# A change to a kernel

A Trainium2 kernel in raw Bass. Each change is traced through the code before it is run; then its result is given, and at the end why.

## The inputs

From the reference program:

~~~python
D_MODEL = 1024
BATCH = 1
SEQ = 512
DEPTH = 2
N_MIXERS = 2
N_GDN_LAYERS = (DEPTH + 1) // 2
N_DIFF_LAYERS = DEPTH // 2
GDN_HEADS = 8
GDN_DK = 128
GDN_DV = 128
GDN_QK = GDN_HEADS * GDN_DK
GDN_V = GDN_HEADS * GDN_DV
GDN_CONV = 4
GDN_CHUNK = 64
GDN_IN = 2 * GDN_QK + 2 * GDN_V + 2 * GDN_HEADS
DIFF_HEADS = 8
DIFF_HD = D_MODEL // (2 * DIFF_HEADS)
DIFF_IN = 3 * D_MODEL
DIFF_Q_BLOCK = 128
ROPE_THETA = 10000.0
FFN_HIDDEN = 2816
FFN_CONV = 3
DEEPNORM_ALPHA = (2.0 * DEPTH) ** 0.25
DEEPNORM_BETA = (8.0 * DEPTH) ** -0.25
LN_EPS = 1e-5
RMS_EPS = 1e-6
kernel_name = "hybrid_gdn_diffattn_convffn_deepnorm"
_drawn_inputs = setup_inputs
def setup_inputs(seed: int = 0) -> dict:
    key = jax.random.key(seed)
    ks = jax.random.split(key, 24)
    f32 = jnp.float32
    nrm = lambda k, shape, s: jax.random.normal(k, shape, f32) * s
    x = jax.random.normal(ks[0], (BATCH, SEQ, D_MODEL), f32)
    offset = jax.random.randint(ks[1], (BATCH, 1), 0, 4096, dtype=jnp.int32)
    positions = offset + jnp.arange(SEQ, dtype=jnp.int32)[None, :]
    ng, nd = N_GDN_LAYERS, N_DIFF_LAYERS
    conv_ch = 2 * GDN_QK + GDN_V
    dt = jnp.exp(jax.random.uniform(ks[2], (ng, GDN_HEADS), f32, math.log(1e-3), math.log(1e-1)))
    return {
        "x": x,
        "positions": positions,
        "gdn_w_in": nrm(ks[3], (ng, D_MODEL, GDN_IN), D_MODEL ** -0.5),
        "gdn_conv_w": nrm(ks[4], (ng, GDN_CONV, conv_ch), GDN_CONV ** -0.5),
        "gdn_a_log": jnp.log(jax.random.uniform(ks[5], (ng, GDN_HEADS), f32, 1.0, 16.0)),
        "gdn_dt_bias": dt + jnp.log(-jnp.expm1(-dt)),
        "gdn_norm_w": 1.0 + nrm(ks[6], (ng, GDN_DV), 0.02),
        "gdn_w_out": nrm(ks[7], (ng, GDN_V, D_MODEL), GDN_V ** -0.5 * DEEPNORM_BETA),
        "diff_w_in": nrm(ks[8], (nd, D_MODEL, DIFF_IN), D_MODEL ** -0.5),
        "diff_lam_q1": nrm(ks[9], (nd, DIFF_HD), 0.1),
        "diff_lam_k1": nrm(ks[10], (nd, DIFF_HD), 0.1),
        "diff_lam_q2": nrm(ks[11], (nd, DIFF_HD), 0.1),
        "diff_lam_k2": nrm(ks[12], (nd, DIFF_HD), 0.1),
        "diff_subln_w": 1.0 + nrm(ks[13], (nd, 2 * DIFF_HD), 0.02),
        "diff_w_out": nrm(ks[14], (nd, D_MODEL, D_MODEL), D_MODEL ** -0.5 * DEEPNORM_BETA),
        "ffn_w_up": nrm(ks[15], (DEPTH, D_MODEL, 2 * FFN_HIDDEN), D_MODEL ** -0.5),
        "ffn_conv_w": nrm(ks[16], (DEPTH, FFN_CONV, 2 * FFN_HIDDEN), FFN_CONV ** -0.5),
        "ffn_conv_b": nrm(ks[17], (DEPTH, 2 * FFN_HIDDEN), 0.01),
        "ffn_w_down": nrm(ks[18], (DEPTH, FFN_HIDDEN, D_MODEL), FFN_HIDDEN ** -0.5 * DEEPNORM_BETA),
        "ln_mix_g": 1.0 + nrm(ks[19], (DEPTH, D_MODEL), 0.02),
        "ln_mix_b": nrm(ks[20], (DEPTH, D_MODEL), 0.01),
        "ln_ffn_g": 1.0 + nrm(ks[21], (DEPTH, D_MODEL), 0.02),
        "ln_ffn_b": nrm(ks[22], (DEPTH, D_MODEL), 0.01),
    }
def setup_inputs(seed=0):
    import zlib
    import numpy as np
    out = dict(_drawn_inputs(seed))
    spreads = {}
    factors = {'gdn_norm_w': 24.165,
     'diff_lam_q1': 34.724,
     'diff_lam_k1': 50.096,
     'diff_lam_k2': 33.04,
     'diff_subln_w': 24.876,
     'ffn_conv_b': 8.0,
     'ln_mix_b': 3.1,
     'ln_ffn_b': 3.054,
     'diff_lam_q2': 8.0}
    for name, (base, spread) in spreads.items():
        noise = np.random.default_rng([zlib.crc32(name.encode()), seed]).standard_normal(out[name].shape)
        drawn = base * np.exp(spread * noise) if base else spread * noise
        out[name] = __import__('jax').numpy.asarray(drawn.astype(out[name].dtype))
    for name, factor in factors.items():
        out[name] = (out[name] * factor).astype(out[name].dtype)
    return out
~~~

## The kernel

This version passes the check below. Parts that the changes do not touch are left out, as marked.

~~~python
from contextlib import ExitStack
import itertools
import math
import numpy as np
import concourse.bass as bass
from concourse import mybir
F32 = mybir.dt.float32
F32R = mybir.dt.float32r
BF16 = mybir.dt.bfloat16
I32 = mybir.dt.int32
ALU = mybir.AluOpType
ACT = mybir.ActivationFunctionType
AX = mybir.AxisListType
ds = bass.ds
P = 128
T = 512
NT = T // P
D = 1024
KT = D // P
HEADS = 8
# ... lines 21 to 28 left out
F32_MAX = float(np.finfo(np.float32).max)
ROOT_MAX = 1.8446e19
SMALL = 2.0 ** -8
LAM_INIT = 0.8 - 0.6 * math.exp(-0.3)
# ... lines 33 to 39 stand in the diff
            (14, 1, 4), (15, 0, 5), (15, 1, 5)]
HELD = WS
OUT_BANKS = [[(0, 1), (2, 3), (4, 6), (5, 7)], [(0, 1), (2, 3), (4, 5), (6, 7)], [(0, 1), (4, 5), (6, 7), (2, 3)],
             [(0, 1), (2, 3), (4, 5), (6, 7)]]
TURN_BANKS = [OUT_BANKS[1], OUT_BANKS[0], OUT_BANKS[1], OUT_BANKS[2]]
UP_BANKS = [(0, 1, 2, 3), (0, 1, 4, 5)]
POOL_TB = 2
C_GDN_IN = 0
C_GDN_OUT = C_GDN_IN + 4 * HEADS
# ... lines 49 to 56 left out
T_GDN_IN = 0
T_UP = [T_GDN_IN + 4 * HEADS, 0]
T_QK = T_UP[0] + 2 * JT
T_UP[1] = T_QK + 2 * HEADS
# ... lines 61 to 72 stand in the diff
ID, ID_N = numbered(["q1", "q2", "k1", "k2", "v1", "v2", "q norm", "k norm"])
TWO_PI = 2.0 * math.pi
def two_pi_parts():
    rest, parts = TWO_PI, []
# ... lines 77 to 83 left out
def build(nc, a):
    ctx = ExitStack()
    with ctx:
        def sb(name, shape, dt=F32):
            return ctx.enter_context(nc.sbuf_tensor(name, shape, dt))
        def sem(name):
            return ctx.enter_context(nc.semaphore(name))
# ... lines 91 to 100 left out
        scr = sb("scr", [P, 2, T])
        vec = sb("vec", [P, 5, P])
        cos = sb("cos", [P, T])
        sin = sb("sin", [P, T])
# ... lines 105 to 112 stand in the diff
        ident_16 = sb("ident_16", [P, P], BF16)
        causal_16 = sb("causal_16", [P, P], BF16)
        beta = sb("beta", [P, NT, HEADS])
# ... lines 116 to 149 left out
        qT, kT, vT, gT = ([place("y", 4 * e + i, f"{n}T{e}", [P, T]) for e in BOTH] for i, n in enumerate("qkvg"))
# ... lines 151 to 155 left out
        PB, ROW, KD, ER, DT, DD, LT, TM, TT, RW, RV, QD = (pair(n, i) for i, n in enumerate(
            ["PB", "ROW", "KD", "ER", "DT", "DD", "LT", "TM", "TT", "RW", "RV", "QD"]))
        WN, AT, LM = ROW, DT, DD
# ... lines 159 to 185 left out
        bank = [ctx.enter_context(nc.psum_tensor(f"bank{i}", [P, T], F32)) for i in range(8)]
        def X(e, i):
            return bank[2 + 3 * e + i]
        raw_loaded = [sem(f"raw_loaded{i}") for i in range(RAW)]
        hi_ready, lo_ready, chunk_done = sem("hi_ready"), sem("lo_ready"), sem("chunk_done")
        bank_read = [sem("bank_read0"), sem("bank_read1")]
# ... lines 192 to 199 stand in the diff
        vec_turned, vec_ready = sem("vec_turned"), sem("vec_ready")
        ab_psum, ab_dve, ab_act = sem("ab_psum"), sem("ab_dve"), sem("ab_act")
        rope_dve, rope_act = sem("rope_dve"), sem("rope_act")
        lam_dve, lam_act = sem("lam_dve"), sem("lam_act")
        in_act, in_dve, in_sums = sem("in_act"), sem("in_dve"), sem("in_sums")
        d_pe, d_dve, d_act, d_pool = sem("d_pe"), sem("d_dve"), sem("d_act"), sem("d_pool")
        tb_done, ln_act, ln_dve, ln_pool = sem("tb_done"), sem("ln_act"), sem("ln_dve"), sem("ln_pool")
        f_act, f_dve = sem("f_act"), sem("f_dve")
        v_psum, v_out = sem("v_psum"), sem("v_out")
        wab_act, wab_dve, abT_act = sem("wab_act"), sem("wab_dve"), sem("abT_act")
        t_pe, t_dve, t_act, v_head = sem("t_pe"), sem("t_dve"), sem("t_act"), sem("v_head")
        rot_pe, rope_pool, rope_head = sem("rot_pe"), sem("rope_pool"), sem("rope_head")
# ... lines 212 to 232 left out
        rows_dram = nc.dram_tensor("decay_rows", (HEADS, T), F32, kind="Internal").ap()
# ... lines 234 to 237 left out
        def split_hi(act, base, it, r):
            s = (base + r) % WS
            act.wait_ge(raw_loaded[(base + r) % RAW], 16 * ((base + r) // RAW + WS // RAW * it + 1))
            if not (isinstance(it, int) and base + WS * it + r < WS):
                act.wait_ge(chunk_done, base + WS * it + r - WS + 1)
            nc.scalar.activation(w_hi[:, s, :], raw[:, (base + r) % RAW, :], ACT.Copy).then_inc(hi_ready, 1)
        def split_lo(dve, base, it, r):
            s = (base + r) % WS
            dve.wait_ge(hi_ready, base + WS * it + r + 1)
            nc.vector.tensor_tensor(w_lo[:, s, :], raw[:, (base + r) % RAW, :], w_hi[:, s, :].bitcast(F32),
                                    ALU.subtract).then_inc(lo_ready, 1)
# ... lines 249 to 252 left out
        def hold_lo(dve, c):
            dve.wait_ge(hi_ready, c + 1)
            hi, lo = chunk_at(c)
            nc.vector.tensor_tensor(lo[:, :], raw[:, c % RAW, :], hi[:, :].bitcast(F32),
                                    ALU.subtract).then_inc(lo_ready, 1)
# ... lines 258 to 265 left out
        def _(sp):
# ... lines 267 to 313 left out
            def load_gb(i):
# ... lines 315 to 318 left out
                for j in range(2):
                    sp.dma_start(gb[:, j, :], a[names[j]][i // 2].partition_broadcast(P)).then_inc(gb_loaded, 16)
            def load_row(h):
                if h == 0:
                    sp.wait_ge(rows_stored, 16 * NT)
# ... lines 324 to 330 stand in the diff
            sp.wait_ge(ab_act, 8)
            for n in range(NT):
                sp.dma_start(rows_dram[:, n * P:(n + 1) * P], gcol_t[n * HEADS:(n + 1) * HEADS, :]).then_inc(rows_stored, 16)
# ... lines 334 to 373 left out
        def _(pool):
            m = [0]
            def made(ins):
                m[0] += 1
                ins.then_inc(masks_ready, 1)
                pool.wait_ge(masks_ready, m[0])
            def select(view, op, fill, base, pattern, cm):
                made(nc.gpsimd.affine_select(out=view, in_=view, compare_op=op, fill=fill, base=base,
                                             pattern=pattern, channel_multiplier=cm))
# ... lines 383 to 386 left out
            made(nc.gpsimd.memset(ones[:, :], 1.0))
            made(nc.gpsimd.memset(upto[:, :], 1.0))
            select(upto[:, :], ALU.is_ge, 0.0, 0, [[1, P]], -1)
            made(nc.gpsimd.memset(after[:, :], 1.0))
            select(after[:, :], ALU.is_gt, 0.0, 0, [[-1, P]], 1)
            made(nc.gpsimd.memset(from_mid[:, :], 0.0))
            made(nc.gpsimd.memset(from_mid[P // 2:, :], 1.0))
# ... lines 394 to 408 stand in the diff
            select(ident_16[:, :], ALU.not_equal, 1.0, 0, [[-1, P]], 1)
            made(nc.gpsimd.memset(swap[:, :], 0.0))
            v = swap[:, :].rearrange("p (b h j) -> p b h j", b=2, h=2)
            select(v[:, :, 0, :], ALU.not_equal, -1.0, -32, [[-64, 2], [-1, 32]], 1)
            select(v[:, :, 1, :], ALU.not_equal, 1.0, 0, [[-64, 2], [-1, 32]], 1)
            assert m[0] == N_MASKS
            def rep(mask):
                return mask.unsqueeze(1).to_broadcast([P, NT, P])
            pool.wait_ge(ab_dve, AB_DVE)
            pool.wait_ge(vec_ready, 5)
            pool.wait_ge(rope_dve, ROPE_DVE)
            pool.wait_ge(rope_act, 2)
            pool.wait_ge(lam_dve, LAM_DVE)
# ... lines 422 to 428 stand in the diff
                    pool.wait_ge(in_dve, 1 + ID_N * h + ID["q norm"])
                    nc.gpsimd.tensor_tensor(QD[e][:, :, :], qT[e][:, :].rearrange("p (n t) -> p n t", n=NT),
                                            ER[e][:, :, :], ALU.mult).then_inc(d_pool, 1)
# ... lines 432 to 443 stand in the diff
                    if tb == 0:
                        pool.wait_ge(gb_loaded, 32 * (i + 1))
                    pool.wait_ge(ln_dve, LN_N * i + LN["n", tb])
                    nc.gpsimd.tensor_tensor(y, y, gb[:, 0, :], ALU.mult).then_inc(ln_pool, 1)
                    pool.wait_ge(ln_pool, LP_N * i + LP["g", tb])
                    nc.gpsimd.tensor_tensor(y, y, gb[:, 1, :], ALU.add).then_inc(ln_pool, 1)
# ... lines 450 to 470 left out
        def _(act):
            def hi(j, tb):
# ... lines 473 to 514 left out
            def tap(h, r):
                act.wait_ge(chunk_done, 4 * h + r + 1)
                act.wait_ge(in_act, 1 + IA_N * h + (IA["q silu"] if r == 3 else 0))
                nc.scalar.activation(scr[:, r % 2, :], bank[r % 2][:, :], ACT.Copy,
                                     scale=gcw(3, (r - 1) * 8 + h)).then_inc(in_act, 1)
            def silu(h, e, r):
# ... lines 521 to 523 left out
                if r < 3:
                    act.wait_ge(in_act, 1 + IA_N * h + IA["qk"[r - 1] + " silu"])
                    nc.scalar.activation(sq_qk[r - 1][:, :], dst[:, :], ACT.Square).then_inc(in_act, 1)
            def norm_ln(h, e, i):
                act.wait_ge(in_sums, 2 * h + i + 1)
                nc.scalar.activation(sq_qk[i][:, :], X(e, i)[:, :], ACT.Ln, bias=bias_rms).then_inc(in_act, 1)
            def norm_exp(h, i):
                act.wait_ge(in_act, 1 + IA_N * h + IA["qk"[i] + " ln"])
                nc.scalar.activation(sq_qk[i][:, :], sq_qk[i][:, :], ACT.Exp, scale=-0.5).then_inc(in_act, 1)
            def step(h, e, more):
                def v3(b):
                    return b[:, :].rearrange("p (n t) -> p n t", n=NT)
# ... lines 536 to 542 stand in the diff
                                                   bias=col[:, n, ds(h, 1)], scale=sign)
                    ins.then_inc(d_act, 1)
                for dst, key in ((DD, "DDr"), (DT, "DTr")):
                    act.wait_ge(d_act, 1 + h * ACT_N + ACT_AT[key])
                    nc.scalar.activation(dst[e][:, :, :], dst[e][:, :, :], ACT.Exp, scale=-1.0).then_inc(d_act, 1)
                for n in range(NT):
                    ins = nc.scalar.activation(ER[e][:, n, :], ROW[e][:, n, :], ACT.Exp, bias=gmid[:, n, ds(h, 1)])
                ins.then_inc(d_act, 1)
# ... lines 551 to 568 stand in the diff
                nc.scalar.activation(WN[e][:, :, :], v3(X(e, 0)), ACT.Copy, scale=-1.0).then_inc(d_act, 1)
                if more:
                    silu(h + 1, 1 - e, 2)
                for n in range(1, NT):
                    pe(f"v{n}")
                    nc.scalar.activation(S_V[e][:, 1, :], X(e, 1)[:, n * P:(n + 1) * P], ACT.Copy).then_inc(d_act, 1)
                    if more and n < 3:
                        norm_ln(h + 1, 1 - e, n - 1)
                pe("o")
# ... lines 578 to 584 stand in the diff
                nc.scalar.activation(rms, X(e, 0)[:, :], ACT.Ln, bias=bias_rms).then_inc(d_act, 1)
                if more:
                    norm_exp(h + 1, 0)
                    norm_exp(h + 1, 1)
                act.wait_ge(d_act, 1 + h * ACT_N + ACT_AT["ln"])
                nc.scalar.activation(rms, rms, ACT.Exp, scale=-0.5).then_inc(d_act, 1)
            split_hi(act, C_GDN_IN, 0, 3)
            act.wait_ge(ab_psum, 7)
            nc.scalar.activation(gcol_t[0:NT * HEADS, :], bank[2][0:NT * HEADS, 192:192 + P], ACT.Copy).then_inc(ab_act, 1)
            tap(0, 1)
            silu(0, 0, 1)
            split_hi(act, C_GDN_IN, 0, 4)
            tap(0, 2)
            silu(0, 0, 2)
# ... lines 599 to 604 stand in the diff
            act.wait_ge(ab_dve, AB_DVE)
            with act.Fori(0, PAIRS - 1) as it:
                for e in BOTH:
                    step(2 * it + e, e, True)
# ... lines 609 to 694 left out
            def step(it, r):
                h = 2 * it + r
                more = not (isinstance(h, int) and h == HEADS - 1)
# ... lines 698 to 757 left out
        def _(dve):
# ... lines 759 to 766 left out
            def lo(j, tb):
# ... lines 768 to 784 left out
            def table(t, shift, k):
# ... lines 786 to 790 left out
                for i, part in enumerate(two_pi_parts()):
                    dve.wait_ge(rope_dve, k + 2 + i)
                    nc.vector.scalar_tensor_tensor(t[:, :], turns[:, :], -part, src[:, :], ALU.mult,
                                                   ALU.add).then_inc(rope_dve, 1)
                    src = t
                dve.wait_ge(rope_dve, k + 6)
                nc.vector.tensor_scalar(t[:, :], t[:, :], shift * TWO_PI, 3.1415925, ALU.add, ALU.min).then_inc(rope_dve, 1)
# ... lines 798 to 800 left out
            split_lo(dve, 0, 0, 2)
            table(cos, 0.25, 10)
            for i in range(5):
# ... lines 804 to 809 stand in the diff
            dve.wait_ge(ab_dve, 1)
            a_in, z = ab[:, 0, :, 0:HEADS], ab[:, 1, :, 0:HEADS]
            row = heads_row[:, 1, :].unsqueeze(1).to_broadcast([P, NT, HEADS])
            nc.vector.tensor_tensor(a_in, a_in, row, ALU.add).then_inc(ab_dve, 1)
            dve.wait_ge(ab_dve, 2)
            nc.vector.scalar_tensor_tensor(z, a_in, -1.0, a_in, ALU.mult, ALU.max).then_inc(ab_dve, 1)
# ... lines 816 to 820 left out
            nc.vector.reciprocal(beta[:, :, :], ab[:, 1, :, HEADS:]).then_inc(ab_dve, 1)
# ... lines 822 to 834 left out
            for i in range(2):
                ins = nc.vector.tensor_tensor(lamp[:, i, :], lamv[:, 2 * i, :], lamv[:, 2 * i + 1, :], ALU.mult)
# ... lines 837 to 845 left out
            def tap(h, r, j):
                i, acc, sh = r - 1, scr[:, r % 2, :], j + 1
                name = "qkv"[i]
                if j == 0:
                    dve.wait_ge(in_act, 1 + IA_N * h + IA[name + " tap"])
                else:
                    dve.wait_ge(in_dve, 1 + ID_N * h + ID[f"{name}{j}"])
                ins = nc.vector.scalar_tensor_tensor(acc[:, sh:T], bank[r % 2][:, 0:T - sh], gcw(3 - sh, i * 8 + h),
                                                     acc[:, sh:T], ALU.mult, ALU.add)
                ins.then_inc(in_dve if j < 2 else bank_read[r % 2], 1)
            def norms(h, e):
                for i, name in enumerate("qk"):
                    dve.wait_ge(in_act, 1 + IA_N * h + IA[name + " exp"])
# ... lines 859 to 864 stand in the diff
                def own(name):
                    dve.wait_ge(d_dve, D_DVE0 + h * DVE_N + DVE_AT[name])
                def act(name):
                    dve.wait_ge(d_act, 1 + h * ACT_N + ACT_AT[name])
                def v3(b):
                    return b[:, :].rearrange("p (n t) -> p n t", n=NT)
                def rep(mask):
                    return mask.unsqueeze(1).to_broadcast([P, NT, P])
                def bc(t):
                    return t[:, :, ds(h, 1)].to_broadcast([P, NT, P])
                def masked(i):
                    pe(f"P{LEVELS[i]}")
                    nc.vector.tensor_tensor(PB[e][:, :, :], v3(X(e, 0)), rep(level[:, i + 1, :]),
                                            ALU.mult).then_inc(d_dve, 1)
                def added(i):
                    s = LEVELS[i]
                    if i < len(LEVELS) - 1:
                        pe(f"T{s}")
                        old = halves(TM[e][:, :, :].rearrange("p n t -> p (n t)"), s, 0)
                        nc.vector.tensor_tensor(old, halves(X(e, 1)[:, :], s, 0), old, ALU.add).then_inc(d_dve, 1)
                    pe(f"TT{s}")
                    old = halves(TT[e][:, :, :].rearrange("p n t -> p (n t)"), s, 1)
                    nc.vector.tensor_tensor(old, halves(X(e, 2)[:, :], s, 1), old, ALU.add).then_inc(d_dve, 1)
                pe("kk")
                act("DD")
# ... lines 890 to 936 stand in the diff
                    for j in range(3):
                        tap(h + 1, 2, j)
                for n in range(NT - 1):
                    pe(f"S{n}")
# ... lines 941 to 952 stand in the diff
                out, slot = TM[e][:, :, :].rearrange("p n t -> p (n t)"), ds(h, 1)
                u = u_hi[:, slot, :].rearrange("p a t -> p (a t)")
                dve.wait_ge(d_act, 1 + h * ACT_N + ACT_AT["rms"])
                nc.vector.tensor_tensor(TM[e][:, :, :], v3(X(e, 2)), LT[e][:, :, :], ALU.mult).then_inc(d_dve, 1)
                own("o1")
                nc.vector.scalar_tensor_tensor(out, out, gdn_nw, gT[e][:, :], ALU.mult, ALU.mult).then_inc(d_dve, 1)
                own("og")
                nc.vector.tensor_copy(u, out).then_inc(d_dve, 1)
                own("hi")
                nc.vector.tensor_tensor(u_lo[:, slot, :].rearrange("p a t -> p (a t)"), out, u.bitcast(F32),
                                        ALU.subtract).then_inc(d_dve, 1)
            split_lo(dve, C_GDN_IN, 0, 3)
            for j in range(3):
                tap(0, 1, j)
            split_lo(dve, C_GDN_IN, 0, 4)
            for j in range(3):
                tap(0, 2, j)
# ... lines 970 to 976 stand in the diff
            step(HEADS - 2, 0, True)
            step(HEADS - 1, 1, False)
            def stats(i, tb):
                def own(*key):
                    dve.wait_ge(ln_dve, LN_N * i + LN[key if len(key) > 1 else key[0]])
                for half in range(2):
# ... lines 983 to 985 left out
                    nc.vector.scalar_tensor_tensor(z, z, ALPHA, psum, ALU.mult,
                                                   ALU.add).then_inc(ln_dve, 1)
# ... lines 988 to 1104 left out
            def scaled_out(h):
                n_own(h, "flag")
                for qb in range(NT):
                    block_o = att_o[:, qb * P:(qb + 1) * P]
                    ins = nc.vector.tensor_scalar(block_o, block_o, att_rms[:, 1, qb:qb + 1], None, ALU.mult)
# ... lines 1110 to 1116 left out
            def step(it, r):
                h = 2 * it + r
                first = isinstance(h, int) and h == 0
                more = not (isinstance(h, int) and h == HEADS - 1)
                def own(*key):
                    dve.wait_ge(t_dve, 1 + h * TD_N + TD[key])
# ... lines 1123 to 1186 left out
        def _(pe):
            def turn(j, tb):
                for half in range(2):
                    for q in range(4):
                        k = 4 * half + q
                        ins = nc.tensor.transpose(bank[TURN_BANKS[j][tb][half]][:, q * P:(q + 1) * P],
# ... lines 1193 to 1204 left out
            def unit(i, tb, k, c, K, hi, lo, held, done):
                pe.wait_ge(lo_ready, c + 1)
                tok, (high, low) = slice(tb * P, (tb + 1) * P), chunk_at(c)
                for half in range(2):
                    out, cols = bank[OUT_BANKS[i][tb][half]][:, :], slice(half * T, (half + 1) * T)
                    nc.tensor.matmul(out, hi[:, k, tok], high[:, cols], start=(k == 0), stop=False)
                    nc.tensor.matmul(out, hi[:, k, tok], low[:, cols], start=False, stop=False)
                    ins = nc.tensor.matmul(out, lo[:, k, tok], high[:, cols], start=False, stop=(k == K - 1))
# ... lines 1213 to 1216 left out
            def block_products(b, s, k, last, cols=slice(0, T)):
                hi, lo = (w[:, s, k * P:(k + 1) * P] for w in (w_hi, w_lo))
# ... lines 1219 to 1221 left out
                ins = nc.tensor.matmul(out, lo, x_hi[:, k, cols], start=False, stop=last)
# ... lines 1223 to 1236 left out
            def step(h, e, more):
                def dve(name):
                    pe.wait_ge(d_dve, D_DVE0 + h * DVE_N + DVE_AT[name])
                def act(name):
                    pe.wait_ge(d_act, 1 + h * ACT_N + ACT_AT[name])
                def pool(name):
                    pe.wait_ge(d_pool, 1 + h * POOL_N + POOL_AT[name])
                def fill(p0, p1):
                    if more:
                        project(h + 1, p0, p1)
                    else:
                        for q in range(p0 * 2 * GDN_AHEAD // (4 * KT), p1 * 2 * GDN_AHEAD // (4 * KT)):
                            if q == 0:
# ... lines 1250 to 1257 stand in the diff
                def four(i, lhsT, rhs, turn=False):
                    for n in range(NT):
                        out = X(e, i)[:, n * P:(n + 1) * P]
                        if turn:
                            ins = nc.tensor.transpose(out, lhsT(n), ident[:, :])
                        else:
                            ins = nc.tensor.matmul(out, lhsT(n), rhs(n), start=True, stop=True)
                    ins.then_inc(d_pe, 1)
                def part(i, lhsT, rhs, s, h):
                    for n in range(NT):
                        c = slice(n * P, (n + 1) * P)
                        ins = nc.tensor.matmul(halves(X(e, i)[:, c], s, h), lhsT[e][:, n, :], halves(rhs[e][:, n, :], s, h),
                                               start=True, stop=True)
                    ins.then_inc(d_pe, 1)
                def at(t):
                    return lambda n: t[e][:, n, :]
# ... lines 1274 to 1293 stand in the diff
                        dve("T0")
# ... lines 1295 to 1313 stand in the diff
                dve(f"TT{LEVELS[-1]}")
                S, V = S_V[e][:, 0, :], S_V[e][:, 1, :]
                for n in range(NT):
                    c = slice(n * P, (n + 1) * P)
                    ins = nc.tensor.matmul(X(e, 1)[:, c], TT[e][:, n, :], RV[e][:, n, :], start=True, stop=(n == 0))
                    if n > 0:
                        dve(f"S{n - 1}")
                        ins = nc.tensor.matmul(X(e, 1)[:, c], WN[e][:, n, :], S, start=False, stop=True)
                    ins.then_inc(d_pe, 1)
# ... lines 1323 to 1354 left out
            for k in range(KT):
                nc.tensor.matmul(bank[2][:, :], wab_hi[:, k, :], x_hi[:, k, :], start=(k == 0), stop=False)
                nc.tensor.matmul(bank[2][:, :], wab_hi[:, k, :], x_lo[:, k, :], start=False, stop=False)
                ins = nc.tensor.matmul(bank[2][:, :], wab_lo[:, k, :], x_hi[:, k, :], start=False, stop=(k == KT - 1))
# ... lines 1359 to 1364 left out
            for i in range(NT):
                ins = nc.tensor.transpose(bank[2][:, 16 * i:16 * i + 16], abT[0:16, i * P:(i + 1) * P],
# ... lines 1367 to 1476 left out
            def turned_out(h):
                pe.wait_ge(n_dve, ND_N * h + ND["o"])
                for qb in range(NT):
                    c = slice(qb * P, (qb + 1) * P)
                    ins = nc.tensor.transpose(bank[3][:, c], att_o[:, c], ident[:, :])
                ins.then_inc(n_pe, 1)
            def step(it, r):
                h = 2 * it + r
                last = isinstance(h, int) and h == HEADS - 1
                def dve(*key):
                    pe.wait_ge(t_dve, 1 + h * TD_N + TD[key])
                def act(*key):
                    pe.wait_ge(t_act, 1 + h * TA_N + TA[key])
                def fill(p0, p1):
                    if last:
                        for q in range(len(ATT_FILL)):
                            if p0 <= ATT_FILL[q][0] < p1:
                                if q == 0:
                                    pe.wait_ge(bank_read[0], T_UP[1] // 2 + 1)
                                    pe.wait_ge(bank_read[1], T_UP[1] // 2 + 1)
                                if ATT_FILL[q][1:] == (1, 0):
                                    act("exp", 2, 1)
                                mixer_unit(1, *ATT_FILL[q][1:])
                    else:
                        project_qk(h + 1, (r + 1) % 2, p0, p1)
# ... lines 1502 to 1512 left out
                def turn(qb):
# ... lines 1514 to 1516 left out
                    for kb_ in range(qb + 1):
                        c = slice(kb_ * P, (kb_ + 1) * P)
                        ins = nc.tensor.transpose(bank[2][:, c], Pm[qb % 2][:, c], ident[:, :])
                    ins.then_inc(t_pe, 1)
                def values(qb):
                    act("PT", qb)
                    for kb_ in range(qb + 1):
                        ins = nc.tensor.matmul(bank[3][:, qb * P:(qb + 1) * P], PTs[qb % 2][:, kb_ * P:(kb_ + 1) * P],
# ... lines 1525 to 1527 left out
                first = isinstance(h, int) and h == 0
# ... lines 1529 to 1586 left out
TD, TD_N = numbered([*highest(0), *mixed(0), *highest(1), *mixed(1), *highest(2), *highest(3), *mixed(2), *mixed(3)])
TP, TP_N = numbered([("sc", 0, 0), ("sc", 0, 1), ("sc", 1, 0), ("sc", 1, 1), ("turn", 0), ("sc", 2, 0), ("sc", 2, 1),
                     ("turn", 1), ("sc", 3, 0), ("sc", 3, 1), ("turn", 2), ("turn", 3), "pv"])
RD, RD_N = numbered(["rope2 q", "qr", "rope2 k", "kr"])
ND, ND_N = numbered(["oc", "ms", "inv", "flag", "o", "lo"])
NA, NA_N = numbered(["sq", "std", "hi"])
D_DVE0 = 1 + DVE_N
# ... lines 1594 to 1600 stand in the diff
    at, n = {}, 0
    for stage, tb, half in itertools.product(range(5), range(NT), range(2)):
        if half == 1 and tb == NT - 1:
            at[stage, tb, half] = "chunk", last[stage] + 1
# ... lines 1605 to 1632 left out
~~~

## The check

Each version is built for the chip and then run in the instruction-level simulator with its race detector on. The run must end, and the outputs must be finite and agree with the reference within bounds. A version can fail by a data race, a semaphore race, a deadlock, NaN or inf, wrong values, a read of memory that it has not written, or a refusal by the build. The simulator fills memory that was never written with NaN and refuses most reads of bytes that still belong to an earlier tile.

## Change 1, to the kernel above

~~~diff
--- before.py
+++ after.py
@@ -33,7 +33,9 @@
 SLOT = 1024
 RAW = 2
 WS = 4
-LEVELS = [2, 4, 8, 16, 32, 64]
+BASE = 8
+NB = P // BASE
+LEVELS = [8, 16, 32, 64]
 GDN_AHEAD = HEADS - 1
 ATT_AHEAD = HEADS - 2
 ATT_FILL = [(1, 0, 0), (7, 0, 1), (8, 0, 2), (9, 0, 3), (10, 1, 0), (11, 1, 1), (12, 1, 2), (13, 1, 3), (14, 0, 4),
@@ -61,12 +63,15 @@
 BOTH = (0, 1)
 def numbered(keys):
     return {k: i + 1 for i, k in enumerate(keys)}, len(keys)
-LV = [f"{k}{s}" for s in LEVELS for k in ("P", "T", "TT") if (k, s) != ("T", LEVELS[-1])]
-PE_AT, PE_N = numbered(["kk", "qk", "kt", "lt", "vt"] + LV
+def levels(first):
+    return [f"P{LEVELS[0]}", *first, f"T{LEVELS[0]}", f"TT{LEVELS[0]}"] + [
+        f"{k}{s}" for s in LEVELS[1:] for k in ("P", "T", "TT") if (k, s) != ("T", LEVELS[-1])]
+SOLVE = ["c0"] + [f"{k}{m}" for m in range(BASE - 2, 0, -1) for k in "ca"]
+PE_AT, PE_N = numbered(["kk", "qk", "kt", "lt", "bc"] + levels(["tt", "vt"])
                        + ["v0", "w", "S0", "v1", "S1", "v2", "S2", "v3", "o", "ms"])
-DVE_AT, DVE_N = numbered(["L", "T0a", "T0", "A", "Rw", "kd", "Rv"] + LV + ["S0", "S1", "S2", "o1", "og", "hi", "lo"])
-ACT_AT, ACT_N = numbered(["DDr", "DTr", "DD", "DT", "er", "LT", "v0", "w", "v1", "v2", "v3", "sq", "ln", "rms"])
-POOL_AT, POOL_N = numbered(["qd", "mA", "TTa", "TT"])
+DVE_AT, DVE_N = numbered(["L", "Lb", "Lc", "R", "A", *SOLVE, "T0", "Rw"] + levels(["kd"]) + ["Rv"] + ["S0", "S1", "S2", "o1", "og", "hi", "lo"])
+ACT_AT, ACT_N = numbered(["DDr", "DTr", "DD", "DT", "er", "LT", "TT", "v0", "w", "v1", "v2", "v3", "sq", "ln", "rms"])
+POOL_AT, POOL_N = numbered(["qd", "mA"])
 ORDER = (3, 0, 1, 2)
 IA, IA_N = numbered(["q tap", "q silu", "q sq", "k tap", "k silu", "k sq", "q ln", "k ln", "v tap",
                      "q exp", "k exp", "v silu"])
@@ -105,8 +110,12 @@
         ident = sb("ident", [P, P])
         upto = sb("upto", [P, P])
         after = sb("after", [P, P])
-        level = sb("level", [P, 7, P])
-        level1T = sb("level1T", [P, P])
+        level = sb("level", [P, len(LEVELS) + 1, P])
+        same = sb("same", [P, P])
+        place_in = sb("place_in", [P, BASE])
+        Lc = sb("Lc", [P, NT, BASE])
+        Tc = sb("Tc", [P, NT, BASE])
+        step_c = sb("step_c", [P, NT, BASE])
         ones = sb("ones", [P, P])
         mean_h = sb("mean_h", [P, P])
         swap = sb("swap", [P, P])
@@ -192,8 +201,9 @@
         x_loaded = [sem(f"x_loaded{i}") for i in range(NT)]
         params_loaded, rope_loaded, stored = sem("params_loaded"), sem("rope_loaded"), sem("stored")
         wab_loaded, wab_zero, gb_loaded = sem("wab_loaded"), sem("wab_zero"), sem("gb_loaded")
-        rows_stored, row_loaded = sem("rows_stored"), sem("row_loaded")
+        rows_stored, row_loaded = sem("rows_stored"), [sem("row_loaded0"), sem("row_loaded1")]
         masks_ready, eps_ready = sem("masks_ready"), sem("eps_ready")
+        place_ready = sem("place_ready")
         turned = sem("turned")
         x_split = sem("x_split")
         x_hi_ready = sem("x_hi_ready")
@@ -324,7 +334,7 @@
                 if h >= 2:
                     sp.wait_ge(d_pe, 1 + (h - 2) * PE_N + PE_AT["v3"])
                 sp.dma_start(ROW[h % 2][:, :, :].rearrange("p n t -> p (n t)"),
-                             rows_dram[h].partition_broadcast(P)).then_inc(row_loaded, 16)
+                             rows_dram[h].partition_broadcast(P)).then_inc(row_loaded[h % 2], 16)
             load_gb(0)
             for c in range(RAW, 5):
                 load_gdn(c // 8, c % 8)
@@ -394,15 +404,20 @@
             select(from_mid[:, :], ALU.is_ge, 0.0, 0, [[1, P]], -1)
             select(from_mid[0:P // 2, 0:P // 2], ALU.is_ge, -1.0, 0, [[1, P // 2]], -1)
             made(nc.gpsimd.memset(mean_h[:, :], 1.0 / P))
-            made(nc.gpsimd.memset(level[:, :, :], 0.0))
-            for i, s in enumerate([1] + LEVELS):
-                v = level[:, i, :].rearrange("p (b h j) -> p b h j", h=2, j=s)[:, :, 0, :]
+            made(nc.gpsimd.memset(same[:, :], 1.0))
+            v = same[:, :].rearrange("p (b j) -> p b j", j=BASE)
+            select(v, ALU.is_ge, 0.0, 0, [[-BASE, NB], [0, BASE]], 1)
+            select(v, ALU.is_ge, 0.0, BASE - 1, [[BASE, NB], [0, BASE]], -1)
+            made(nc.gpsimd.memset(level[:, 0, :], -1.0))
+            v = level[:, 0, :].rearrange("p (b j) -> p b j", j=BASE)
+            select(v, ALU.is_gt, 0.0, 0, [[-BASE, NB], [-1, BASE]], 1)
+            select(v, ALU.is_ge, 0.0, BASE - 1, [[BASE, NB], [0, BASE]], -1)
+            made(nc.gpsimd.memset(level[:, 1:, :], 0.0))
+            for i, s in enumerate(LEVELS):
+                v = level[:, i + 1, :].rearrange("p (b h j) -> p b h j", h=2, j=s)[:, :, 0, :]
                 made(nc.gpsimd.memset(v, -1.0))
                 select(v, ALU.is_ge, 0.0, -s, [[-2 * s, P // (2 * s)], [0, s]], 1)
                 select(v, ALU.is_ge, 0.0, 2 * s - 1, [[2 * s, P // (2 * s)], [0, s]], -1)
-            made(nc.gpsimd.memset(level1T[:, :], 0.0))
-            select(level1T[:, :].rearrange("p (b h) -> p b h", h=2)[:, :, 1], ALU.not_equal, -1.0, 0,
-                   [[-2, P // 2]], 1)
             made(nc.gpsimd.memset(causal_16[:, :], 0.0))
             select(causal_16[:, :], ALU.is_ge, -1e30, 0, [[-1, P]], 1)
             made(nc.gpsimd.memset(ident_16[:, :], 0.0))
@@ -422,7 +437,6 @@
             with pool.Fori(0, PAIRS) as it:
                 for e in BOTH:
                     h = 2 * it + e
-                    own = 1 + h * POOL_N
                     from_act = 1 + h * ACT_N
                     pool.wait_ge(d_dve, 1 + h * DVE_N)
                     pool.wait_ge(d_act, from_act + ACT_AT["er"])
@@ -432,12 +446,6 @@
                     pool.wait_ge(d_dve, D_DVE0 + h * DVE_N + DVE_AT["A"])
                     nc.gpsimd.tensor_tensor(AT[e][:, :, :], AT[e][:, :, :], rep(upto[:, :]),
                                             ALU.mult).then_inc(d_pool, 1)
-                    pool.wait_ge(d_act, from_act + ACT_AT["LT"])
-                    nc.gpsimd.tensor_tensor(TT[e][:, :, :], LT[e][:, :, :], rep(level1T[:, :]),
-                                            ALU.mult).then_inc(d_pool, 1)
-                    pool.wait_ge(d_pool, own + POOL_AT["TTa"])
-                    nc.gpsimd.tensor_tensor(TT[e][:, :, :], TT[e][:, :, :], rep(ident[:, :]),
-                                            ALU.add).then_inc(d_pool, 1)
             def affine(i):
                 for tb in range(POOL_TB):
                     y = x_tok[:, tb, :]
@@ -536,7 +544,7 @@
                 def pe(name):
                     act.wait_ge(d_pe, 1 + h * PE_N + PE_AT[name])
                 act.wait_ge(d_dve, 1 + h * DVE_N)
-                act.wait_ge(row_loaded, 16 * h + 16)
+                act.wait_ge(row_loaded[e], 8 * (h - e) + 16)
                 for dst, col, sign, key in ((DD, neg_col, 1.0, "DDr"), (DT, gcol, -1.0, "DTr")):
                     for n in range(NT):
                         ins = nc.scalar.activation(dst[e][:, n, :], ROW[e][:, n, :], ACT.Relu,
@@ -551,18 +559,21 @@
                 silu(h, e, 3)
                 pe("lt")
                 nc.scalar.activation(LT[e][:, :, :], v3(X(e, 0)), ACT.Copy).then_inc(d_act, 1)
-                split_hi(act, C_GDN_IN, h, 6)
+                split_hi(act, C_GDN_IN, h, 7)
                 if more:
                     gate(h + 1, 1 - e)
-                split_hi(act, C_GDN_IN, h, 7)
+                    tap(h + 1, 1)
+                pe("tt")
+                nc.scalar.activation(TT[e][:, :, :], v3(X(e, 1)), ACT.Copy).then_inc(d_act, 1)
                 if not more:
                     for k in range(WS, HEADS):
                         hold_hi(act, C_GDN_OUT + k, (d_dve, D_DVE0 + h * DVE_N))
                 if more:
-                    tap(h + 1, 1)
                     silu(h + 1, 1 - e, 1)
                     split_hi(act, C_GDN_IN, h, 8)
+                    split_hi(act, C_GDN_IN, h, 9)
                     tap(h + 1, 2)
+                    split_hi(act, C_GDN_IN, h, 10)
                 pe("v0")
                 nc.scalar.activation(S_V[e][:, 1, :], X(e, 1)[:, 0:P], ACT.Copy).then_inc(d_act, 1)
                 pe("w")
@@ -578,7 +589,6 @@
                 nc.scalar.activation(PB[e][:, :, :].rearrange("p n t -> p (n t)"), X(e, 2)[:, :],
                                      ACT.Square).then_inc(d_act, 1)
                 if more:
-                    split_hi(act, C_GDN_IN, h, 9)
                     tap(h + 1, 3)
                 rms = LT[e][:, :, :].rearrange("p n t -> p (n t)")
                 pe("ms")
@@ -599,6 +609,7 @@
             norm_ln(0, 0, 0)
             norm_ln(0, 0, 1)
             split_hi(act, C_GDN_IN, 0, 5)
+            split_hi(act, C_GDN_IN, 0, 6)
             tap(0, 3)
             norm_exp(0, 0)
             norm_exp(0, 1)
@@ -804,6 +815,9 @@
                 dve.wait_ge(vec_turned, i + 1)
                 nr = VEC_ROWS[i]
                 nc.vector.tensor_copy(vec[:, i, 0:nr], bank[3 + i][:, 0:nr]).then_inc(vec_ready, 1)
+            dve.wait_ge(masks_ready, 2)
+            nc.vector.tensor_reduce(place_in[:, :], ident[:, :].rearrange("p (b j) -> p j b", j=BASE), AX.X,
+                                    ALU.add).then_inc(place_ready, 1)
             dve.wait_ge(params_loaded, 16 * N_PARAMS)
             dve.wait_ge(ab_psum, 2)
             nc.vector.tensor_copy(ab[:, 0, :, :], bank[2][:, 0:64].rearrange("p (n h) -> p n h", n=NT)).then_inc(ab_dve, 1)
@@ -859,6 +873,24 @@
                     x = (qT, kT)[i][e]
                     nc.vector.scalar_tensor_tensor(x[:, :], sq_qk[i][:, :], P ** -0.5 if i == 0 else 1.0, x[:, :],
                                                    ALU.mult, ALU.mult).then_inc(in_dve, 1)
+            def spread(e):
+                return TT[e][:, 0:2, :].rearrange("p a (b m j) -> p (a b) m j", m=BASE, j=BASE)
+            def solve(h, e):
+                def own(name):
+                    dve.wait_ge(d_dve, D_DVE0 + h * DVE_N + DVE_AT[name])
+                rows_of = X(1 - e, 2)[:, 0:NT * BASE * BASE].rearrange("p (n m j) -> p n m j", m=BASE, j=BASE)
+                dve.wait_ge(d_pe, 1 + h * PE_N + PE_AT["bc"])
+                nc.vector.scalar_tensor_tensor(Tc[:, :, :], rows_of[:, :, BASE - 1, :], place_in[:, BASE - 1:BASE],
+                                               place_in[:, :].unsqueeze(1).to_broadcast([P, NT, BASE]), ALU.mult,
+                                               ALU.add).then_inc(d_dve, 1)
+                before = "c0"
+                for m in range(BASE - 2, 0, -1):
+                    own(before)
+                    nc.vector.tensor_tensor(step_c[:, :, 0:m], rows_of[:, :, m, 0:m],
+                                            Tc[:, :, m:m + 1].to_broadcast([P, NT, m]), ALU.mult).then_inc(d_dve, 1)
+                    own(f"c{m}")
+                    nc.vector.tensor_tensor(Tc[:, :, 0:m], Tc[:, :, 0:m], step_c[:, :, 0:m], ALU.add).then_inc(d_dve, 1)
+                    before = f"a{m}"
             def step(h, e, more):
                 def pe(name):
                     dve.wait_ge(d_pe, 1 + h * PE_N + PE_AT[name])
@@ -890,47 +922,52 @@
                 nc.vector.tensor_tensor(LM[e][:, :, :], v3(X(e, 0)), DD[e][:, :, :], ALU.mult).then_inc(d_dve, 1)
                 own("L")
                 nc.vector.tensor_tensor(TM[e][:, :, :], LM[e][:, :, :], rep(level[:, 0, :]), ALU.mult).then_inc(d_dve, 1)
-                own("T0a")
-                nc.vector.tensor_tensor(TM[e][:, :, :], TM[e][:, :, :], rep(ident[:, :]), ALU.add).then_inc(d_dve, 1)
+                own("Lb")
+                nc.vector.tensor_reduce(Lc[:, :, :], TM[e][:, :, :].rearrange("p n (b j) -> p n j b", j=BASE), AX.X,
+                                        ALU.add).then_inc(d_dve, 1)
+                own("Lc")
+                nc.vector.tensor_tensor(spread(e), Lc[:, :, :].unsqueeze(2).to_broadcast([P, NT, BASE, BASE]),
+                                        place_in[:, :].unsqueeze(1).unsqueeze(3).to_broadcast([P, NT, BASE, BASE]),
+                                        ALU.mult).then_inc(d_dve, 1)
                 pe("qk")
                 act("DT")
                 nc.vector.tensor_tensor(AT[e][:, :, :], v3(X(e, 1)), DT[e][:, :, :], ALU.mult).then_inc(d_dve, 1)
+                solve(h, e)
+                own(SOLVE[-1])
+                nc.vector.tensor_tensor(TM[e][:, :, :].rearrange("p n (b j) -> p n b j", j=BASE),
+                                        Tc[:, :, :].unsqueeze(2).to_broadcast([P, NT, NB, BASE]),
+                                        same[:, :].rearrange("p (b j) -> p b j", j=BASE).unsqueeze(1).to_broadcast(
+                                            [P, NT, NB, BASE]), ALU.mult).then_inc(d_dve, 1)
                 pe("kt")
                 nc.vector.tensor_tensor(RW[e][:, :, :], v3(X(e, 2)), bc(bege), ALU.mult).then_inc(d_dve, 1)
+                masked(0)
                 nc.vector.tensor_tensor(KD[e][:, :, :], v3(X(e, 2)), bc(kdecs), ALU.mult).then_inc(d_dve, 1)
+                split_lo(dve, C_GDN_IN, h, 7)
+                if more:
+                    tap(h + 1, 1, 0)
+                added(0)
                 pe("vt")
-                nc.vector.tensor_tensor(RV[e][:, :, :], v3(X(e, 1)), bc(beta), ALU.mult).then_inc(d_dve, 1)
-                split_lo(dve, C_GDN_IN, h, 6)
+                nc.vector.tensor_tensor(RV[e][:, :, :], v3(X(1 - e, 2)), bc(beta), ALU.mult).then_inc(d_dve, 1)
                 if not more:
-                    split_lo(dve, C_GDN_IN, h, 7)
-                masked(0)
-                added(0)
-                if more:
-                    split_lo(dve, C_GDN_IN, h, 7)
-                else:
                     hold_lo(dve, C_GDN_OUT + 4)
                 masked(1)
                 if more:
-                    tap(h + 1, 1, 0)
+                    tap(h + 1, 1, 1)
                 added(1)
                 if more:
-                    tap(h + 1, 1, 1)
+                    tap(h + 1, 1, 2)
+                else:
+                    hold_lo(dve, C_GDN_OUT + 5)
                 masked(2)
-                if more:
-                    tap(h + 1, 1, 2)
-                added(2)
-                if not more:
-                    hold_lo(dve, C_GDN_OUT + 5)
-                masked(3)
-                added(3)
-                masked(4)
-                added(4)
                 if more:
                     split_lo(dve, C_GDN_IN, h, 8)
                 else:
                     hold_lo(dve, C_GDN_OUT + 6)
-                masked(5)
-                added(5)
+                added(2)
+                if more:
+                    split_lo(dve, C_GDN_IN, h, 9)
+                masked(3)
+                added(3)
                 if not more:
                     hold_lo(dve, C_GDN_OUT + 7)
                 if more:
@@ -941,12 +978,13 @@
                     S, new = S_V[e][:, 0, :], X(e, 0)[:, n * P:(n + 1) * P]
                     if n == 0:
                         nc.vector.tensor_copy(S, new).then_inc(d_dve, 1)
+                        if more:
+                            split_lo(dve, C_GDN_IN, h, 10)
                     else:
                         own(f"S{n - 1}")
                         nc.vector.scalar_tensor_tensor(S, S, ER[e][:, n, P - 1:P], new, ALU.mult,
                                                        ALU.add).then_inc(d_dve, 1)
                 if more:
-                    split_lo(dve, C_GDN_IN, h, 9)
                     for j in range(3):
                         tap(h + 1, 3, j)
                     norms(h + 1, 1 - e)
@@ -970,7 +1008,10 @@
             split_lo(dve, C_GDN_IN, 0, 5)
             for j in range(3):
                 tap(0, 3, j)
+            split_lo(dve, C_GDN_IN, 0, 6)
             norms(0, 0)
+            dve.wait_ge(place_ready, 1)
+            dve.wait_ge(masks_ready, N_MASKS)
             with dve.Fori(0, PAIRS - 1) as it:
                 for e in BOTH:
                     step(2 * it + e, e, True)
@@ -1250,8 +1291,7 @@
                                 pe.wait_ge(bank_read[0], T_UP[0] // 2 + 1)
                                 pe.wait_ge(bank_read[1], T_UP[0] // 2 + 1)
                             if q == 1:
-                                pe.wait_ge(d_act, 1 + (HEADS - 1) * ACT_N)
-                                pe.wait_ge(d_dve, D_DVE0 + (HEADS - 1) * DVE_N)
+                                pe.wait_ge(d_act, 1 + (HEADS - 2) * ACT_N + ACT_AT["ln"])
                             if q == 2 * GDN_AHEAD - 2:
                                 pe.wait_ge(d_dve, D_DVE0 + h * DVE_N)
                             mixer_unit(0, q % 2, q // 2)
@@ -1274,20 +1314,20 @@
                 def cols(t):
                     return lambda n: t[e][:, n * P:(n + 1) * P]
                 pe.wait_ge(d_dve, 1 + h * DVE_N)
-                fill(0, 8)
+                fill(0, 7)
                 pe.wait_ge(in_dve, 1 + ID_N * h + ID["k norm"])
                 four(0, cols(kT), cols(kT))
                 four(1, cols(kT), cols(qT))
                 four(2, cols(kT), None, turn=True)
-                fill(8, 9)
+                fill(7, 9)
                 dve("L")
                 four(0, at(LM), None, turn=True)
                 fill(9, 11)
-                dve("A")
-                pe.wait_ge(in_act, 1 + IA_N * h + IA["v silu"])
-                four(1, cols(vT), None, turn=True)
-                fill(11, 12)
-                p = 12
+                dve("R")
+                nc.tensor.matmul(X(1 - e, 2)[:, 0:NT * BASE * BASE], same[:, :], TT[e][:, 0:2, :].rearrange("p a b -> p (a b)"),
+                                 start=True, stop=True).then_inc(d_pe, 1)
+                fill(11, 16)
+                p = 16
                 for i, s in enumerate(LEVELS):
                     if i == 0:
                         act("LT")
@@ -1295,19 +1335,27 @@
                     else:
                         dve(f"T{LEVELS[i - 1]}")
                     four(0, at(LT), at(TM))
-                    n_fill = 3 if i == 0 else 2
-                    fill(p, p + n_fill)
-                    p += n_fill
-                    dve(f"P{s}")
                     if i == 0:
-                        pool("TT")
-                        dve("Rv")
+                        four(1, at(TM), None, turn=True)
+                        fill(p, p + 1)
+                        p += 1
+                        pe.wait_ge(in_act, 1 + IA_N * h + IA["v silu"])
+                        for n in range(NT):
+                            ins = nc.tensor.transpose(X(1 - e, 2)[:, n * P:(n + 1) * P], vT[e][:, n * P:(n + 1) * P],
+                                                      ident[:, :])
+                        ins.then_inc(d_pe, 1)
+                    fill(p, p + 2)
+                    p += 2
+                    if i == 0:
+                        dve("kd")
+                        act("TT")
                     else:
+                        dve(f"P{s}")
                         dve(f"TT{LEVELS[i - 1]}")
                     if s != LEVELS[-1]:
                         part(1, TT, PB, s, 0)
                     part(2, PB, TT, s, 1)
-                    if more and s == LEVELS[3]:
+                    if more and s == LEVELS[2]:
                         square_sum(h + 1, 1 - e, 0)
                 fill(p, p + 1)
                 p += 1
@@ -1594,7 +1642,7 @@
 R_DVE0 = 1 + RD_N
 VEC_ROWS = [90, 88, 88, 88, 96]
 N_PARAMS = DEPTH * 4 + 2 + 4 + 2 + 4
-N_MASKS = 2 + 1 + 2 + 2 + 4 + 1 + 1 + 3 * 7 + 2 + 2 + 2 + 3
+N_MASKS = 2 + 1 + 2 + 2 + 4 + 1 + 3 + 3 + 1 + 3 * len(LEVELS) + 2 + 2 + 3
 AB_DVE = 12
 def finished():
     last = [C_GDN_OUT + HEADS - 1, C_DOWN[0] + JT - 1, C_V + KT - 1, C_ATT_OUT + HEADS - 1, C_DOWN[1] + JT - 1]
~~~

### Trace

1. Hunks in order.
- Constants: `BASE = 8`, `NB = 16`, `LEVELS = [8, 16, 32, 64]`.
- Tables: `PE_AT`, `DVE_AT`, `ACT_AT`, `POOL_AT` are renumbered; `levels(first)` and `SOLVE` are new.
- SBUF: `level` shrinks to 5 planes and `level1T` goes; `same`, `place_in`, `Lc`, `Tc`, `step_c` arrive.
- Semaphores: `row_loaded` becomes a pair, `place_ready` is new.
- SP: the row load increments `row_loaded[h % 2]`.
- Pool masks: `same`, a new `level[:, 0]`, four level planes. Pool loop: the two TT operations are removed.
- ACT: new `row_loaded` wait, TT copy from X(e,1), splits moved one chunk ahead.
- DVE: `place_in`, `solve`, reordered step, Rv now from X(1-e,2), prelude waits.
- PE: fills re-cut, `bc` matmul, `tt` and `vt` transposes, last-head wait altered.
- `N_MASKS` is recomputed.

2. Row loads. Head h = 2·it + e is load number it on its own semaphore. The wait is `8 * (h - e) + 16` = 16·it + 16: h=0 gives 16, h=1 gives 16, h=6 gives 64, h=7 gives 64. Each parity receives exactly those increments, and the reload of ROW[e] waits for `v3` of head h-2. Closed.

3. Masks. The `made` calls after the ident pair number ones 1, upto 2, after 2, from_mid 4, mean_h 1, same 3, level 0 3, level memset 1, levels 3·4, causal_16 2, ident_16 2, swap 3. The constant lists 2+1+2+2+4+1+3+3+1+12+2+2+3, which agrees, with the leading 2 for the omitted ident lines. `place_in[p, j]` sums ident over b and becomes 1 where p mod 8 = j; DVE waits for `place_ready` and `N_MASKS` before its loop. Whether ident really is the first two masks stands in omitted lines.

4. Space and operand forms. `level` loses 1024 bytes per partition and `level1T` 512; `same` adds 512, `place_in` 32 and three tiles of 128 bytes add 384. The sum shrinks. `spread(e)` takes 2·128 = 256 elements as 4×8×8. The `bc` matmul writes 256 fp32 columns, inside one 512-column bank. In `c0` only `rows_of` is in PSUM; `place_in` is SBUF, so the single-PSUM-tensor limit holds.

5. Bank X(1-e,2), bank 7 for even heads and bank 4 for odd ones. Could `bc` overwrite the previous head's `o`? `bc` waits for `dve("R")` of this head, which lies behind the previous head's `o1` on DVE; that `o1` in turn waits for ACT `rms`, behind the ACT square of the same bank. Closed. Does `vt` overwrite rows still being solved? PE passed `dve("T0")` first, and T0 waits on `own(SOLVE[-1])`, the last use of `rows_of`. Closed. Does the next head's `four(2, ...)` overwrite vt before Rv reads it? It needs `k norm` of h+1, issued after Rv on DVE, with semaphore waits in between. Closed.

6. Bank X(e,1) and TT[e]. `tt` is written after T0, hence after A read `qk`. `act("TT")` precedes `part(1, ...)`, so the copy has left the bank. The spread in TT[e] was read by `bc` before the ACT copy waits on `pe("tt")`. Closed.

7. PE numbering. Table: kk, qk, kt, lt, bc, P8, tt, vt, T8, TT8, P16, and so on. Code: four(0), four(1), four(2), four(0) of LM, bc, four(0) of LT, tt, vt, part(1), part(2), then level 16. It agrees. ACT numbering: LT, TT, v0, w, v1; the code issues them in that order, since taps, silus and splits use other semaphores. Pool numbering: qd, mA; agrees.

8. DVE numbering. The table is `["L", "Lb", "Lc", "R", "A", *SOLVE, "T0", "Rw"] + levels(["kd"]) + ["Rv"] + ["S0", ...]`. L to A are 1 to 5. SOLVE has 1 + 2·6 = 13 entries, 6 to 18. T0 is 19, Rw 20. `levels(["kd"])` gives P8 21, kd 22, T8 23, TT8 24, P16 25, T16 26, TT16 27, P32 28, T32 29, TT32 30, P64 31, TT64 32. Then Rv 33, S0 34.

9. DVE code order. After T0 (19) and RW (20): `masked(0)` is 21, KD 22, `added(0)` 23 and 24. Then `pe("vt")` and `nc.vector.tensor_tensor(RV[e]..., v3(X(1 - e, 2)), bc(beta), ...).then_inc(d_dve, 1)` is increment 25. `masked(1)` is 26, `added(1)` 27 and 28, `masked(2)` 29, `added(2)` 30 and 31, `masked(3)` 32, `added(3)` 33, S0 34. So Rv issues at 25 where the table says 33, and all entries from P16 to TT64 are numbered one too low. Total and S0 onward still match.

10. Effect at level 16 of head 0. PE executes `dve("P16")`, satisfied by position 25, which is Rv's increment, then `dve("TT8")`, position 24. It then issues `part(1, TT, PB, 16, 0)` and `part(2, PB, TT, 16, 1)`, which read PB[0]. DVE writes PB[0] in `masked(1)`, whose increment is 26. Could another wait close this? `four(0, ...)` earlier waited on `dve("T8")`, position 23. The fill at p = 19 to 21 projects inside a chunk whose low half was split before `masked(1)`, and the printed `split_lo` for chunk 8 comes after `masked(2)`; no printed wait of PE covers position 26. The masked write on DVE and the matmul read on PE are unordered.

11. Same shift further on. `dve("T16")` at 26 is met by P16, so the level-32 `four(0, at(LT), at(TM))` reads TM while `added(1)` may still be writing it. `dve("TT64")` at 32 is met by P64, so the v0 matmul reads TT[e] ahead of `added(3)`. The same v0 matmul writes X(e,1), which holds nothing DVE still needs at that level. Values would also be wrong.

12. Remaining places. Chunks: the prelude now splits 3 to 6 and each step 7 to 10, so the chain is continuous. ACT's hi 8 waits for `chunk_done` 4h+5, hi 9 for 4h+6, hi 10 for 4h+7; PE reaches these by fills before v0 and waits there only on LT and TT of ACT, both earlier. `tap(h+1, 1)` on ACT needs `chunk_done` 4h+6, reached by `fill(11, 16)` before `tt`. The last tap of bank 1 on DVE follows `added(1)`, before PE's last projection chunk at p = 24. No cycle appears in the printed lines.

13. Weighing. The row semaphores, masks, borrowed bank and chunk ring close. The misplaced Rv entry is certain on every schedule, because no wait links `masked(1)` to the matmuls that read PB. It is met in head 0 at level 16, ahead of any comparison of outputs. The forecast is a data race between DVE's PB write and PE's PB read, with wrong values behind it.

Verdict before the run: it fails with a data race (chance of passing: 3 in 100).

### Result

The version failed with a data race.

~~~text
RaceCondition: Single-core race (core 0)
READ(PB0_72) without proper synchronization with prior op WRITE(PB0_72) which is DVE instruction #115, but this READ is only synchronized with DVE instructions through #114.
Prior Instruction I-2658 : DVE TensorTensor wait:S[d_pe]>=R[DVE_tmp_2655] out=[dt.float32@PB0_72_set:[[512, 128], [1, 512]]] in=[dt.float32@bank2_set:[[512, 128], [1, 512]], dt.float32@level_set+256:[[640, 128], [0, 4], [1, 128]]] op=AluOpType.mult  update:S[d_dve]++1
Current Instruction I-4987 :  PE Matmult wait:S[d_dve]>=R[PE_tmp_4984] out=[dt.float32@bank3_set:[[512, 128], [32, 4], [1, 16]]] in=[dt.float32@PB0_72_set:[[512, 128], [32, 4], [1, 16]], dt.float32@TT0_88_set:[[512, 128], [1, 128]]] start_tensor_calc=True stop_tensor_calc=True tile_size=(128, 128) tile_position=(0, 0) 
~~~

## Trying a fix

Steps 9 and 10 found this: `PB0_72` is PB[0], DVE #115 is `masked(1)`, #114 Rv, and the bank3 matmul is `part(1, TT, PB, 16, 0)`. "Rv" belongs after "TT8". Separately, the last head's `fill(11, 16)` needs chunk 35, whose `split_lo` stands behind P8.

~~~diff
--- before.py
+++ after.py
@@ -64,11 +64,11 @@
 def numbered(keys):
     return {k: i + 1 for i, k in enumerate(keys)}, len(keys)
-def levels(first):
-    return [f"P{LEVELS[0]}", *first, f"T{LEVELS[0]}", f"TT{LEVELS[0]}"] + [
+def levels(first, then=()):
+    return [f"P{LEVELS[0]}", *first, f"T{LEVELS[0]}", f"TT{LEVELS[0]}", *then] + [
         f"{k}{s}" for s in LEVELS[1:] for k in ("P", "T", "TT") if (k, s) != ("T", LEVELS[-1])]
 SOLVE = ["c0"] + [f"{k}{m}" for m in range(BASE - 2, 0, -1) for k in "ca"]
 PE_AT, PE_N = numbered(["kk", "qk", "kt", "lt", "bc"] + levels(["tt", "vt"])
                        + ["v0", "w", "S0", "v1", "S1", "v2", "S2", "v3", "o", "ms"])
-DVE_AT, DVE_N = numbered(["L", "Lb", "Lc", "R", "A", *SOLVE, "T0", "Rw"] + levels(["kd"]) + ["Rv"] + ["S0", "S1", "S2", "o1", "og", "hi", "lo"])
+DVE_AT, DVE_N = numbered(["L", "Lb", "Lc", "R", "A", *SOLVE, "T0", "Rw"] + levels(["kd"], ["Rv"]) + ["S0", "S1", "S2", "o1", "og", "hi", "lo"])
 ACT_AT, ACT_N = numbered(["DDr", "DTr", "DD", "DT", "er", "LT", "TT", "v0", "w", "v1", "v2", "v3", "sq", "ln", "rms"])
 POOL_AT, POOL_N = numbered(["qd", "mA"])
@@ -941,7 +941,7 @@
                 pe("kt")
                 nc.vector.tensor_tensor(RW[e][:, :, :], v3(X(e, 2)), bc(bege), ALU.mult).then_inc(d_dve, 1)
+                split_lo(dve, C_GDN_IN, h, 7)
                 masked(0)
                 nc.vector.tensor_tensor(KD[e][:, :, :], v3(X(e, 2)), bc(kdecs), ALU.mult).then_inc(d_dve, 1)
-                split_lo(dve, C_GDN_IN, h, 7)
                 if more:
                     tap(h + 1, 1, 0)
~~~

Rv becomes 25, P16 26 and TT64 33, as issued; DVE_N stays 40. In head 7, `fill(11, 16)` covers q = 4 to 6, and q = 6 likely takes chunk 35, before P8. Splitting its low half ahead of `masked(0)` breaks that cycle: its high half needs only "lt" and earlier chunks, and `lo_ready` keeps its order. Space is unchanged. The remaining risk is a fault in left-out lines or in later heads that the race hid. Chance of passing: 84 in 100.

The patched version passed the check.

The run confirms that the patched program ends, free of races and with values within bounds; it was not run on a chip. The patch cures the fault and keeps the whole change. The moved `split_lo`, never run alone, is not proven necessary: chunk 35 rests on the left-out body of `mixer_unit`. It stands earlier in all heads, though the argument concerns the last. "needs only "lt" and earlier chunks" is false: `split_hi` also waits for `raw_loaded`, and stands behind `silu(h, e, 3)`.

## Why change 1 failed

The rule is in the code: `numbered` gives each name its place in a list, so the list must follow the order of the DVE `then_inc(d_dve, 1)` lines. Before the change "Rv" stood ahead of `LV`, and the code issued RV ahead of `masked(0)`, so the two agreed.

A second rule decides the moved `split_lo`: a wait must not stand, in its engine's order, ahead of the increment that its own producer waits for. No run showed that cycle.

A chip could be harmed by the race too. Per the Trainium skill's overview, engines run in parallel and synchronize only through semaphores, so the matmul could take a stale or half-written PB (not run).

The trace in hindsight. The forecast of the trace was right, by the real cause. Steps 8 to 10 decided it; their positions recount correctly.

Step 12 is false twice, and likely a third time. "each step 7 to 10": with `more` false the last head splits only 7, and `hold_hi` and `hold_lo` take the chunks after it. "waits there only on LT and TT of ACT": PE also waits for `in_act` "v silu". "No cycle appears in the printed lines": in the last head `fill(11, 16)` covers q = 4, 5, 6. Unit q = 6 (k = 3, likely chunk 35) needs `lo_ready` 36, whose `split_lo` waits behind P8, issued after that fill. So a deadlock likely follows; the race ended the run first, and no run had the renumbering alone.

Step 13's claim that the "chunk ring close" likely falls with it. The patched version lacks this cycle.

Step 5 calls `own(SOLVE[-1])` the last use of `rows_of`; that entry is a1, which does not read `rows_of`. The last read is c1, just before it, so the order still holds. Step 11's "Values would also be wrong" is a guess. Step 3's ident order rests on left-out lines.

To carry over. When an instruction moves within a stream whose semaphore waits use positions from a hand-ordered name list, recount every name in the list against the order of issue, since an unchanged total hides the shift. Here the wrong names, P16 to TT64, lie between Rv's place in the list and its place in the code. When splits move past products, also recount the last head's fill against the chunk it needs.
